# Two-layer hybrid block: attention, state-space scan, convolution, gated feed-forward layers

A Trainium2 kernel in raw Bass, and a series of changes to it. Each change is traced through the code, then its result is given.

The kernel keeps the residual `H` in SBUF and runs a list of `unit` calls: each streams a weight block from DRAM through the `RAW` slots, multiplies on TensorE into PSUM banks, and calls an evacuation function such as `ev_k2` or `ev_pg`. Side generators (`conv31`, `layer_norm`, `dup_k2`, `attn2` and others) are interleaved with the units, and `drain` runs them to their end. Each engine has its own queue, and every order between engines is a semaphore token: `act` and `dve` also wait on their own engine's count, which with `LAG = 1` means the completion of the preceding instruction. Many buffers share bytes (`SX2b`, `PT2b` and `SCMb` lie over `Z0`, `Z1`, `TA` and `TB`), and the dictionary `rd` holds the token of the last access that a new writer must wait for.

## The inputs

The reference program's inputs, by name, type and shape:

~~~text
x: float32 [1, 256, 2048]
p: float32 [1, 1, 256, 256]
positions: int32 [1, 256]
g_mix: float32 [1, 2048]
w_in: float32 [1, 2048, 10784]
conv_w: float32 [1, 4, 3072]
conv_b: float32 [1, 3072]
dt_bias: float32 [1, 32]
a_log: float32 [1, 32]
d_skip: float32 [1, 32]
g_ssd: float32 [1, 2048]
sinks: float32 [1, 16]
w_attn_br: float32 [1, 1024, 2048]
w_ssd_br: float32 [1, 2048, 2048]
w_o: float32 [1, 2048, 2048]
g_ffn: float32 [1, 2048]
w_gate: float32 [1, 2048, 5632]
w_up: float32 [1, 2048, 5632]
w_down: float32 [1, 5632, 2048]
g_ple: float32 [1, 2048]
w_ple_gate: float32 [1, 2048, 2048]
w_ple_proj: float32 [1, 256, 2048]
g_final: float32 [2048]
rel_bias_2: float32 [32, 16]
mix_norm_g_2: float32 [1, 2048]
w_in_2: float32 [1, 2048, 4656]
cmp_pos_2: float32 [1, 2, 32, 64]
cmp_w1_2: float32 [1, 2, 2048, 64]
cmp_w2_2: float32 [1, 2, 64, 64]
conv_w_2: float32 [1, 31, 1024]
conv_b_2: float32 [1, 1024]
conv_ln_g_2: float32 [1, 1024]
conv_ln_b_2: float32 [1, 1024]
w_out_2: float32 [1, 2048, 2048]
ffn_norm_g_2: float32 [1, 2048]
w_up_2: float32 [1, 2048, 11264]
ffn_conv_w_2: float32 [1, 3, 11264]
ffn_conv_b_2: float32 [1, 11264]
w_down_2: float32 [1, 5632, 2048]
final_norm_g_2: float32 [2048]
~~~

## The kernel

This version passes the check below. Parts that the changes do not touch are left out, as marked.

~~~python
from collections import deque
import numpy as np
import concourse.bass as bass
from concourse import mybir
F32 = mybir.dt.float32
F32R = mybir.dt.float32r
I32 = mybir.dt.int32
ALU = mybir.AluOpType
ACT = mybir.ActivationFunctionType
AXX = mybir.AxisListType.X
P = 128
T = 256
D = 2048
KD = D // P
FFN = 5632
NEG = -1e30
NSUB = 4
NRAW = 6
NHL = 4
LEAD = 3
LAG = 1
MATS = ["ident", "rot", "dup0", "dup1", "rdup0", "rdup1", "triu", "negT", "ones", "anti"]
VECS = [("g_mix", 16), ("cw", 96), ("cb", 24), ("g_ssd", 16), ("dsk", 16), ("g_ffn", 16), ("g_ple", 16),
        ("g_fin", 16), ("gm2", 16), ("cw2", 248), ("cb2", 8), ("lng", 8), ("lnb", 8), ("gf2", 16),
        ("fcw", 264), ("fcb", 88), ("gfin2", 16), ("invf", 1)]
VOFF = {}
_o = 0
for _n, _w in VECS:
    VOFF[_n] = (_o, _w)
    _o += _w
NVEC = _o
class Queues:
    def __init__(self, sems):
        self.sems = sems
        self.q = {k: [] for k in ("pe", "act", "dve", "pool", "sp")}
        self.count = {k: 0 for k in sems}
        self.seen = {}
# ... lines 38 to 52 left out
    def run(self, eng, e):
        for item in self.q[eng]:
            if item[0] == "wait":
                e.wait_ge(item[1], item[2])
            else:
                _, fn, sem, by = item
                ins = fn(e)
                if sem is not None:
                    ins.then_inc(sem, by)
class Side:
    def __init__(self):
        self.todo, self.live, self.width = deque(), [], 1
    def extend(self, gens):
        self.todo.extend(gens)
# ... lines 67 to 77 left out
    def drain(self):
        while self.todo or self.live:
            self.step()
class Acts:
    def __init__(self, tensor, base, n):
        self.t, self.base, self.n = tensor, base, n
        self.ready = [None] * n
        self.read = None
    def hi(self, k):
        return self.t[:, self.base + k, 0:T]
    def lo(self, k):
        return self.t[:, self.base + k, T:2 * T]
def hybrid_block_kernel(nc, a, out):
    names = ["pe", "act", "dve", "pool"]
    sems = {n: nc.alloc_semaphore(f"s_{n}") for n in names}
    for i in range(NRAW):
        sems[f"w{i}"] = nc.alloc_semaphore(f"s_w{i}")
    for n in ("cm", "mk", "p1", "p2", "cv", "row", "pos", "x0", "x1", "x2", "x3", "c33", "ohc", "rel", "bmw", "bmr", "p", "w1k", "w1v", "w2c", "out"):
        sems[n] = nc.alloc_semaphore(f"s_d_{n}")
    Q = Queues(sems)
    BASE = 16512
    top = [BASE]
    def place(name, shape, dt=F32, at=None):
        n = 4
        for s in shape[1:]:
            n *= s
        if at is None:
            at = top[0]
            top[0] += (n + 31) // 32 * 32
        return nc.alloc_sbuf_tensor_at(name, shape, dt, offset=at)
    RAW = [place(f"raw{i}", [P, NSUB, 256]) for i in range(NRAW)]
    WH = [place(f"wh{i}", [P, NSUB, 256], F32R) for i in range(NHL)]
    WL = [place(f"wl{i}", [P, NSUB, 256], F32R) for i in range(NHL)]
# ... lines 111 to 116 left out
    H = place("H", [P, 16, T])
    M9 = place("M9", [P, len(MATS), P])
    CV = place("CV", [P, NVEC])
    RB = [place("RB0", [P, T + 2]), place("RB1", [P, T + 2])]
    SQA = place("SQA", [P, 2, T])
    at_z = top[0]
    Z = [place("Z0", [P, 2, 286]), place("Z1", [P, 2, 286])]
    TA = place("TA", [P, 2, T])
    TB = place("TB", [P, 2, T])
    TC = place("TC", [P, 2, T])
    ROW = place("ROW", [P, 80])
    NAT = place("NAT", [P, 8, 2, 32])
    at_nat = top[0] - 2048
    W2 = nc.alloc_sbuf_tensor_at("W2C", [64, 2, 64], F32, offset=at_nat)
    GAT = nc.alloc_sbuf_tensor_at("GAT", [P, 2, 48], F32, offset=at_nat + 1024)
    CBI = place("CBI", [P, 30, 16])
    SM = place("SM", [P, 64])
    G12 = place("G12", [P, 16])
    assert top[0] <= 229368, top[0]
    XS = place("XS", [P, 16, T], at=at_ch)
    MG = place("MG", [P, 16, T], at=at_ch + 16384)
    QT = place("QT", [P, 8, T], at=at_ch + 16384)
    KDU = place("KDU", [P, 4, T], at=at_ch + 24576)
    VN = place("VN", [P, 2, T], at=at_ch + 28672)
    KT1 = place("KT1", [P, 2, T], at=at_ch + 30720)
    sc = at_big + 16384
    BCT = place("BCT", [P, 8, T], at=sc)
    COS = place("COS", [P, T], at=sc + 8192)
    SIN = place("SIN", [P, T], at=sc + 9216)
# ... lines 146 to 148 left out
    RO = place("RO", [P, 2, 2, T], at=sc + 18432)
    PI = place("PI", [P, T], I32, at=sc + 22528)
    XD = place("XD", [P, 2, 512], at=sc + 8192)
    XDS = place("XDS", [P, 512], at=sc + 12288)
    STG = place("STG", [P, 512], at=sc + 14336)
    BNC = place("BNC", [P, 3, P], at=sc + 16384)
    DEC = [place(f"DEC{i}", [P, 4, P], at=sc + 17920 + 2048 * i) for i in range(2)]
    CXE = [place(f"CXE{i}", [P, 4, P], at=sc + 22016 + 2048 * i) for i in range(2)]
    ECS = place("ECS", [P, 4, P], at=sc + 26112)
    C33 = place("C33", [33, 400], at=at_big)
    OHC = place("OHC", [33, 3840], at=sc + 12288)
    RV = place("RV", [16, 384], at=at_big + 2048)
    BM = place("BM", [P, 16, T], at=at_ch)
# ... lines 162 to 165 left out
    VC = place("VC", [15, T], at=bg + 4096)
    KDC = place("KDC", [P, 4, 15], at=bg + 5120)
    SX2 = [place("SX2a", [P, 2, 384], at=bg + 5376), place("SX2b", [P, 2, 384], at=at_z)]
    PT2 = [place("PT2a", [P, 2, 384], at=bg + 8448), place("PT2b", [P, 2, 384], at=at_z + 4576)]
    SCM = [place("SCMa", [P, 2, 2, 15], at=bg + 11520), place("SCMb", [P, 2, 2, 15], at=at_z + 3072)]
    BLK = place("BLK", [P, 32, 30], at=bg + 5376)
    KTC = place("KTC", [P, 2, T], at=bg + 9216)
    PSC = place("PSC", [P, 2, 32], at=bg + 11264)
    GCM = place("GCM", [64, 60], at=bg + 11776)
    GTM = place("GTM", [64, 60], at=bg + 12032)
    W1 = [place("W1K", [P, 32, 64], at=at_ah), place("W1V", [P, 32, 64], at=at_ah + 8192)]
    BMR = place("BMR", [P, 16, T], at=at_ah + 16384)
    CC = [place(f"CC{i}", [P, T], at=at_ah + (8 + i) * 2048 + 1024) for i in range(8)]
    PPT = place("PPT", [P, 2, T], at=at_ch)
    PHL = place("PHL", [P, 2, 512], F32R, at=at_ch + 2048)
    PR = place("PR", [P, 16, T], at=at_ch + 8192)
    PS = nc.alloc_psum_tensor("PS", [P, 8, 512], F32)
    scratch = nc.dram_tensor("bias_rows", [16, 384], F32).ap()
    def mat(n):
        return M9[:, MATS.index(n), :]
    def vec(n, i=0, w=1):
        o = VOFF[n][0] + i
        return CV[:, o:o + w]
    def pe(fn, *w, inc=False):
        return Q.put("pe", fn, w, "pe" if inc else None)
    def act(fn, *w):
        return Q.put("act", fn, (*w, ("act", Q.count["act"] + 1 - LAG)), "act")
    def dve(fn, *w):
        return Q.put("dve", fn, (*w, ("dve", Q.count["dve"] + 1 - LAG)), "dve")
    def pool(fn, *w):
        return Q.put("pool", fn, w, "pool")
    def load(eng, name, dst, src, *w):
        return Q.put(eng, lambda e: e.dma_start(dst, src), w, name, 16)
    def mm(o, l, r, start=True, stop=True):
        return lambda e: e.matmul(o, l, r, start=start, stop=stop, skip_group_check=True)
    def tr(o, i, ident):
        return lambda e: e.transpose(o, i, ident)
    def tt(o, x, y, op):
        return lambda e: e.tensor_tensor(o, x, y, op)
    def ts(o, x, s1, s2, o0, o1=None):
        if o1 is None:
            return lambda e: e.tensor_scalar(o, x, s1, None, o0)
        return lambda e: e.tensor_scalar(o, x, s1, s2, o0, o1)
    def stt(o, x, s, y, o0, o1):
        return lambda e: e.scalar_tensor_tensor(out=o, in0=x, scalar=s, in1=y, op0=o0, op1=o1)
    def af(o, x, f, **k):
        return lambda e: e.activation(o, x, f, **k)
    def cp(o, x):
        return lambda e: e.tensor_copy(o, x)
    ADD, SUB, MUL, MAX, MIN = ALU.add, ALU.subtract, ALU.mult, ALU.max, ALU.min
    def two(ap):
        return ap.unsqueeze(1).broadcast_to([ap.shape[0], 2, ap.shape[1]])
    def last(ap, n):
        return ap.unsqueeze(ap.ndim).broadcast_to(list(ap.shape) + [n])
    def bank(b):
        return PS[:, b, :].rearrange("p (m t) -> p m t", m=2)
    free = {b: None for b in range(8)}
    rd = {}
    def f32(ap):
        return ap.bitcast(F32)
    def split_to(dst, k, v, tok, scale=1.0, *w):
        hi = act(af(dst.hi(k), v, ACT.Copy, scale=scale), tok, *w)
        lo = dve(stt(dst.lo(k), v, scale, f32(dst.hi(k)), MUL, SUB), hi, tok, *w)
        dst.ready[k] = lo
        return lo
    units = []
    def unit(w, row0, nk, c0, rhs, evac, nc_=256, natural=False, gens=(), before=None, mid=None,
             banks=(0, 1, 2), pace=1):
        units.append(dict(w=w, row0=row0, nk=nk, c0=c0, rhs=rhs, evac=evac, nc=nc_, nat=natural,
                          gens=list(gens), before=before, mid=mid, banks=banks, pace=pace))
# ... lines 236 to 246 left out
        def fetch(s):
            u, k, n = subs[s]
            r0 = u["row0"] + k * P
            src = u["w"][r0:r0 + n * P, u["c0"]:u["c0"] + u["nc"]].rearrange("(t p) n -> p t n", p=P)
            tok = load("sp", f"w{s % NRAW}", RAW[s % NRAW][:, 0:n, 0:u["nc"]], src, rawfree.get(s - NRAW))
            hilo[s] = tok
# ... lines 253 to 330 left out
    def drain(_=None):
        side.drain()
    class Norm:
        def __init__(self, i, n, eps):
            self.i, self.n, self.eps = i, n, eps
            self.tok = None
            self.first = True
# ... lines 338 to 346 left out
        def finish(self, b=7):
# ... lines 348 to 360 left out
            return self.tok
        def rb(self):
            return RB[self.i][:, 0:T]
        def rn(self, c):
            return RB[self.i][:, T + c:T + c + 1]
# ... lines 366 to 377 left out
    def clear_pads(*w):
        for i in range(2):
            pads[i] = pool(lambda e, i=i: e.memset(Z[i][:, :, 0:30], 0.0), *w)
    clear_pads()
    sinks, dtb, alog = ROW[:, 0:16], ROW[:, 16:48], ROW[:, 48:80]
    NSK = SM[:, 0:16]
# ... lines 384 to 386 left out
    def start():
# ... lines 388 to 398 left out
        BIGM = 12582912.0
# ... lines 400 to 432 left out
    def ev_q(i):
        def f(b, tok):
            o = QT[:, 2 * i:2 * i + 2, :]
            v = dve(stt(o, bank(b), 0.125, two(N1.rb()), MUL, MUL), tok, N1.tok)
            st1["q"][i] = v
            return v
        return f
# ... lines 440 to 451 left out
    def ev_k(b, tok):
        v = dve(tt(KT1[:, :, :], bank(b), two(N1.rb()), MUL), tok, N1.tok)
        st1["k"] = v
        return v
# ... lines 456 to 467 left out
    def ev_v(b, tok):
        for c in range(2):
            v = act(af(VN[:, c, :], PS[:, b, c * T:(c + 1) * T], ACT.Copy, scale=N1.rn(c)), tok, N1.tok)
        st1["v"] = v
        return v
    AT = Acts(BIGt, 0, 8)
    def attn1(t):
# ... lines 475 to 478 left out
        for hh in range(2):
            q, k = QT[hh * 64:hh * 64 + 64, t, :], KDU[hh * 64:hh * 64 + 64, j, :]
            pe(mm(PS[:, S0 + hh, 0:128], q[:, 0:128], k[:, 0:128]), st1["q"][t // 2], st1["kd"][j], free[S0], free[S0 + 1])
            tok = pe(mm(PS[:, S0 + hh, 128:384], q[:, 128:256], k[:, 0:256]), inc=True)
        v = dve(tt(SX[:, :, :], PS[:, S0:S0 + 2, 0:384], two(MK1[:, :]), ADD), tok, mkt, rd.get(kx))
        free[S0] = free[S0 + 1] = v
        NM, DEN, ES, RC = (SM[:, 16 + 16 * u + 4 * i:20 + 16 * u + 4 * i].rearrange("p (h b) -> p h b", b=2) for i in range(4))
# ... lines 486 to 520 left out
    def n_(i):
        return NAT[:, i, :, :]
    DT, AN, NCS, DSE = n_(0), n_(1), n_(2), n_(3)[:, 0, :]
    def ev_dt(b, tok):
        x, ax, e_, s_, q_, w_ = DT, n_(4), n_(5), n_(6), n_(7), AN
        for c in range(2):
            v = dve(stt(x[:, c, :], PS[:, b, c * 32:(c + 1) * 32], N1.rn(c), dtb, MUL, ADD), tok, N1.tok, rowt)
        fr = v
        v = dve(ts(ax, x, -1.0, None, MUL), v)
        v = dve(tt(ax, ax, x, MAX), v)
        s = act(af(e_, ax, ACT.Exp, scale=-1.0), v)
        v = dve(ts(s_, e_, 2.0, None, ADD), s)
        v = dve(lambda e: e.reciprocal(s_, s_), v)
        v = dve(tt(s_, s_, e_, MUL), v)
        v = dve(tt(q_, s_, s_, MUL), v)
        v = dve(ts(w_, q_, 1.0 / 17, 1.0 / 15, MUL, ADD), v)
        for c in (13, 11, 9, 7, 5, 3, 1):
            v = dve(tt(w_, w_, q_, MUL), v)
            v = dve(ts(w_, w_, 1.0 / c, None, ADD), v)
        v = dve(tt(w_, w_, s_, MUL), v)
        v = dve(ts(x, x, 0.0, None, MAX), v)
        v = dve(stt(x, w_, 2.0, x, MUL, ADD), v)
        v = dve(stt(AN, x, -1.0, alog.unsqueeze(1).broadcast_to([P, 2, 32]), MUL, MUL), v, st1["aex"])
        st1["dt"] = v
        return fr
    def cums():
        o = PS[:, 7, :]
        for c in range(2):
            pe(mm(o[:, c * 32:(c + 1) * 32], mat("triu"), AN[:, c, :]), st1["dt"], free[7])
        tok = pe(mm(o[:, 64:96], mat("ones"), AN[:, 0, :]), inc=True)
        yield
        v = dve(ts(NCS, o[:, 0:64].rearrange("p (c h) -> p c h", c=2), -1.0, None, MUL), tok)
        v = dve(tt(DSE, o[:, 64:96], NCS[:, 0, :], ADD), v)
        free[7] = v
        st1["cs"] = act(af(DSE, DSE, ACT.Exp), v)
        yield
    xbc_ready = [None] * 12
    def ev_xbc(i):
        def f(b, tok):
            z = Z[i % 2]
            fr = v = dve(tt(z[:, :, 30:286], bank(b), two(N1.rb()), MUL), tok, N1.tok, pads[i % 2], rd.get(f"Z{i % 2}"))
            for k in range(4):
                w = v
                for m in range(2):
                    c = 2 * i + m
                    x = z[:, m, 27 + k:27 + k + T]
                    if k == 0:
                        v = dve(ts(TA[:, m, :], x, vec("cw", 4 * c), vec("cb", c), MUL, ADD), w, rd.get("TA"))
                    else:
                        v = dve(stt(TA[:, m, :], x, vec("cw", 4 * c + k), TA[:, m, :], MUL, ADD), w)
            s = act(af(TB[:, :, :], TA[:, :, :], ACT.Tanh, scale=0.5), v, rd.get("TB"))
            v = dve(stt(TC[:, :, :], TB[:, :, :], 1.0, TA[:, :, :], ADD, MUL), s, rd.get("TC"))
            rd["TB"] = v
            dst = XS[:, 2 * i:2 * i + 2, :] if i < 8 else BCT[:, 2 * (i - 8):2 * (i - 8) + 2, :]
            xbc_ready[i] = rd["TC"] = act(af(dst, TC[:, :, :], ACT.Copy, scale=0.5), v)
            return fr
        return f
    y_ready = [None] * 8
    def ssd(g):
        rdy = [xbc_ready[2 * g], xbc_ready[2 * g + 1], xbc_ready[8 + g // 2], xbc_ready[10 + g // 2], st1["cs"]]
        Bt, Ct = BCT[:, g, :], BCT[:, 4 + g, :]
        for c in range(2):
            for i in range(4):
                tok = pe(tr(PS[:, 3 + c, i * P:(i + 1) * P], XS[:, 4 * g + i, c * P:(c + 1) * P], mat("ident")),
                         *rdy, free[3], free[4], inc=True)
# ... lines 586 to 629 left out
        for n in range(4):
# ... lines 631 to 642 left out
            for i in range(2):
                tile = 4 * g + 2 * hf + i
                y = XS[:, tile, c * P:(c + 1) * P]
                v = dve(stt(y, y, vec("dsk", tile), PS[:, 6, i * P:(i + 1) * P], MUL, ADD), tok)
            free[6] = v
            if c == 1:
# ... lines 649 to 660 left out
    def ev_ga(i):
        def f(b, tok):
            v = dve(tt(TA[:, :, :], bank(b), two(N1.rb()), MUL), tok, rd.get("TA"))
            rd["TA"] = s = act(af(MG[:, 2 * i:2 * i + 2, :], TA[:, :, :], ACT.Tanh, scale=0.5), v)
            mg[i] = s
            return v
        return f
    def ev_oa(i):
        def f(b, tok):
            o = MG[:, 2 * i:2 * i + 2, :]
            mg[i] = dve(stt(o, o, 1.0, bank(b), ADD, MUL), tok, mg[i])
            return mg[i]
        return f
# ... lines 674 to 677 left out
    YH = Acts(BIGt, 0, 16)
    N2 = Norm(1, D, 1e-5)
    def ev_z(i):
        def f(b, tok):
            z = Z[i % 2][:, :, 30:286]
            fr = v = dve(tt(z, bank(b), two(N1.rb()), MUL), tok)
            s = act(af(TA[:, :, :], z, ACT.Tanh, scale=0.5), v, rd.get("TA"))
            v = dve(stt(TA[:, :, :], TA[:, :, :], 1.0, z, ADD, MUL), s)
            v = dve(stt(TC[:, :, :], TA[:, :, :], 0.5, XS[:, 2 * i:2 * i + 2, :], MUL, MUL), v, rd.get("TC"),
                    y_ready[i])
            N2.add(TC[:, :, :], v)
            for m in range(2):
                k = 2 * i + m
                rd["TC"] = act(af(YH.hi(k), TC[:, m, :], ACT.Copy, scale=vec("g_ssd", k)), v, AT.read, st1["ssd"])
                YH.ready[k] = dve(stt(YH.lo(k), TC[:, m, :], vec("g_ssd", k), f32(YH.hi(k)), MUL, SUB), rd["TC"],
                                  AT.read, st1["ssd"])
            return fr
        return f
    def before_z():
        drain()
        st1["ssd"] = rd["XD"]
    for i in range(8):
        unit(w_in, 0, 16, 1536 + 256 * i, U1, ev_z(i), before=before_z if i == 0 else None)
    GSB = XS
    gs = [None] * 8
    def ev_gs(i):
        def f(b, tok):
            v = dve(tt(TA[:, :, :], bank(b), two(N1.rb()), MUL), tok, rd.get("TA"))
            rd["TA"] = gs[i] = act(af(GSB[:, 2 * i:2 * i + 2, :], TA[:, :, :], ACT.Tanh, scale=0.5), v)
            return v
        return f
    for i in range(8):
        unit(w_in, 0, 16, 8736 + 256 * i, U1, ev_gs(i), mid=N2.finish if i == 0 else None)
    MH = Acts(AHt, 0, 16)
    def ev_os(i):
        def f(b, tok):
            s_ = slice(2 * i, 2 * i + 2)
            fr = v = dve(tt(TA[:, :, :], bank(b), two(N2.rb()), MUL), tok, N2.tok, rd.get("TA"))
            v = dve(stt(TA[:, :, :], GSB[:, s_, :], 1.0, TA[:, :, :], ADD, MUL), v, gs[i])
            v = dve(tt(TA[:, :, :], TA[:, :, :], MG[:, s_, :], ADD), v)
            for m in range(2):
                split_to(MH, 2 * i + m, TA[:, m, :], v, 0.5, U1.read)
            rd["TA"] = MH.ready[2 * i + 1]
            return fr
# ... lines 722 to 724 left out
    def ev_h(i, nxt=None, norms=(), prev=lambda: None):
        def f(b, tok):
            h = H[:, 2 * i:2 * i + 2, :]
            fr = v = dve(tt(h, h, bank(b), ADD), tok, rd.get("H"))
            if nxt is not None:
                finish_h(i, v, nxt, norms, prev())
            return fr
        return f
    def finish_h(i, v, nxt, norms, pw):
        h = H[:, 2 * i:2 * i + 2, :]
        dst, gv = nxt
        for m in range(2):
            k = 2 * i + m
            s = act(af(dst.hi(k), H[:, k, :], ACT.Copy, scale=gv(k)), v, pw)
            dst.ready[k] = dve(stt(dst.lo(k), H[:, k, :], gv(k), f32(dst.hi(k)), MUL, SUB), s, pw)
        for n in norms:
            n.add(h, v)
# ... lines 742 to 745 left out
    def mhw():
        return MH.ready[15]
    WIDE = (0, 1, 2, 3, 4)
    def ffn(wg, gcol, wu, ucol, wd, fin, norm, evg, evu, last_h, free0, between=None):
        fr = free0
        for half in range(2):
            A = Acts(BIGt, 0, 22)
# ... lines 753 to 762 left out
    def evg1(half, i, A):
        def f(b, tok):
            z = Z[i % 2][:, :, 30:286]
            fr = v = dve(tt(z, bank(b), two(N3.rb()), MUL), tok, N3.tok)
            s = act(af(TA[:, :, :], z, ACT.Tanh, scale=0.5), v, rd.get("TA"))
            rd["g"] = dve(stt(TA[:, :, :], TA[:, :, :], 1.0, z, ADD, MUL), s)
            return fr
        return f
    def evu1(half, i, A, fr_):
        def f(b, tok):
            fr = v = dve(tt(TC[:, :, :], bank(b), two(N3.rb()), MUL), tok, rd.get("TC"), N3.tok)
            v = dve(tt(TC[:, :, :], TC[:, :, :], TA[:, :, :], MUL), v, rd["g"])
            for m in range(2):
                split_to(A, 2 * i + m, TC[:, m, :], v, 0.5, fr_())
            rd["TC"] = A.ready[2 * i + 1]
            return fr
# ... lines 779 to 781 left out
    PH = Acts(PHL, 0, 2)
    pr = [None] * 8
    def load_p():
        pt = load("pool", "p", PPT[:, :, :], a["pT"].rearrange("(t p) n -> p t n", p=P), F1.read)
        for k in range(2):
            split_to(PH, k, PPT[:, k, :], pt, 1.0, F1.read)
    def ev_pp(i):
        def f(b, tok):
            pr[i] = act(af(PR[:, 2 * i:2 * i + 2, :], bank(b), ACT.Copy), tok, F1.read)
            return pr[i]
        return f
    def p_units():
        units[-2]["mid"] = load_p
        for i in range(8):
            unit(a["w_ple_proj"], 0, 2, 256 * i, PH, ev_pp(i), banks=WIDE)
# ... lines 797 to 801 left out
    def ev_pg(i):
        def f(b, tok):
            h = H[:, 2 * i:2 * i + 2, :]
            fr = v = dve(tt(TA[:, :, :], bank(b), two(N4.rb()), MUL), tok, N4.tok, rd.get("TA"))
            s = act(af(TA[:, :, :], TA[:, :, :], ACT.Tanh, scale=0.5), v)
            v = dve(stt(TC[:, :, :], TA[:, :, :], 1.0, PR[:, 2 * i:2 * i + 2, :], ADD, MUL), s, pr[i], rd.get("TC"))
            rd["TA"] = v
            v = dve(stt(h, TC[:, :, :], 0.5, h, MUL, ADD), v, rd.get("H"))
            finish_h(i, v, (U2, lambda k: G12[:, k:k + 1]), [], A1.read)
            N5.add(h, v)
            for m in range(2):
                s = act(af(TB[:, m, :], H[:, 2 * i + m, :], ACT.Square, scale=vec("g_fin", 2 * i + m)), v, rd["TB"])
            if i == 0:
                rd["TB"] = sqb[0] = dve(cp(SQB, TB[:, :, :]), s)
            else:
                rd["TB"] = sqb[0] = dve(tt(SQB, SQB, TB[:, :, :], ADD), s, sqb[0])
            return fr
        return f
    SQB = Z[1][:, :, 30:286]
    for i in range(8):
        unit(a["w_ple_gate"], 0, 16, 256 * i, P1H, ev_pg(i), mid=N4.finish if i == 0 else None, banks=WIDE)
    st2 = {"q": [None] * 4, "kd": {}, "v": {}}
    RX = RB[0]
    RU = RB[1]
    def join():
        t5 = N5.finish(7)
        o = PS[:, 6, :]
        pe(mm(o[:, 0:T], mat("ones"), SQB[:, 0, :], True, False), sqb[0], free[6])
        pe(mm(o[:, 0:T], mat("ones"), SQB[:, 1, :], False, True))
        for c in range(2):
            pe(mm(o[:, T + c:T + c + 1], SQB[:, 0, c * P:(c + 1) * P], mat("ones")[:, 0:1], False, False))
            t = pe(mm(o[:, T + c:T + c + 1], SQB[:, 1, c * P:(c + 1) * P], mat("ones")[:, 0:1], False, True), inc=True)
        rd["SQB"] = t
        yield
        ta = TA[:, :, :].rearrange("p a b -> p (a b)")[:, 0:T + 2]
        v = dve(tt(ta, RX[:, :], RX[:, :], MUL), t5, rd.get("TA"))
        v = dve(stt(ta, o[:, 0:T + 2], 1.0 / D, ta, MUL, MUL), v, t)
        free[6] = v
        v = dve(ts(ta, ta, 1e-6, None, ADD), v)
        s = act(af(ta, ta, ACT.Sqrt), v)
        v = dve(lambda e: e.reciprocal(ta, ta), s)
        N6.tok = dve(tt(RU[:, :], ta, RX[:, :], MUL), v)
        for k in range(16):
            v = dve(stt(H[:, k, :], H[:, k, :], vec("g_fin", k), RX[:, 0:T], MUL, MUL), t5, U2.ready[15])
        st2["x"] = v
        rd["TA"] = v
        st2["bmr"] = load("pool", "bmr", BMR[:, :, :], bass.AP(scratch.tensor, 0, [[1, P], [384, 16], [1, T]]), st1["bmw"],
                          P1H.read)
        w1 = a["cmp_w1"]
        for kv in range(2):
            src = w1[kv].rearrange("(l d) e -> d l e", d=64)
            for hp in range(2):
                st2[f"w1{kv}"] = load("pool", "w1k" if kv == 0 else "w1v", W1[kv][hp * 64:hp * 64 + 64, :, :], src,
                                      P1H.read)
        st2["w2"] = load("pool", "w2c", W2[:, 0:2, :], a["cmp_w2"].rearrange("k d e -> d k e"), P1H.read)
        yield
    def turn_bias():
        for i in range(4):
            for b in range(2):
                h = 4 * i + 2 * b
                tok = pe(mm(PS[:, 3 + b, :], mat("anti"), BMR[:, h:h + 2, :]), st2["bmr"], free[3 + b], inc=True)
            rd["CC"] = tok
            yield
            for b in range(2):
                h = 4 * i + 2 * b
                s = act(af(BM[:, h:h + 2, :], bank(3 + b), ACT.Copy), tok, st2["x"])
                free[3 + b] = s
        st2["bm"] = s
        yield
    w_in2 = a["w_in_2"]
    def ev_cmp(kv):
        def f(b, tok):
            v = dve(tt(KTC[:, :, :], bank(b), two(N6.rb()), MUL), tok, N6.tok, rd.get("KTC"))
            blk = BLK[:, :, :].rearrange("p l (t n) -> p l t n", t=2)
            pos = a_pos[kv]
            for t in range(2):
                base = KTC[:, t, :]
                fr2 = dve(tt(blk[:, :, t, :],
                             bass.AP(KTC, t * T, [[2 * T, P], [1, 32], [16, 15]]),
                             last(pos, 15), ADD), v, rd.get("BLK"), *st2["pos"])
            rd["BLK_w"] = fr2
            return v
        return f
    a_pos = [None, None]
    def compress(kv):
        bd = BLK[:, :, :]
        for hp in range(2):
            for l in range(32):
                tok = pe(mm(PS[0:64, 3 + hp, 0:30], W1[kv][hp * 64:hp * 64 + 64, l, :],
                            bd[hp * 64:hp * 64 + 64, l, :], l == 0, l == 31),
                         rd["BLK_w"], st2[f"w1{kv}"], free[3], free[4], inc=l == 31)
        rd["BLK"] = rd["KTC"] = tok
        gv = GTM[:, :].rearrange("p (h n) -> p h n", h=2)
        v = dve(cp(gv, PS[0:64, 3:5, 0:30]), tok, rd.get("GTM"))
        free[3] = free[4] = v
        s = act(af(GCM[:, :], GTM[:, :], ACT.Tanh, scale=0.5), v, rd.get("GCM"))
        v = dve(stt(GCM[:, :], GCM[:, :], 1.0, GTM[:, :], ADD, MUL), s)
        v = dve(ts(GCM[:, :], GCM[:, :], 0.5, None, MUL), v)
        yield
        if kv == 0:
            for hh in range(2):
                tok = pe(mm(PS[hh * 64:hh * 64 + 64, 5, 0:60], W2[:, 0, :], GCM[:, :]), v, st2["w2"], free[5], inc=True)
            o = KDC[:, :, :].rearrange("p (t h) n -> p t h n", h=2)
            x = PS[:, 5, 0:60].rearrange("p (h t n) -> p t h n", h=2, t=2)
            for t in range(2):
                v = dve(cp(o[:, t], x[:, t]), tok, rd.get("KDC"))
            st2["kdc"] = free[5] = v
        else:
            for t in range(2):
                for hp in range(2):
                    c = (2 * t + hp) * 64
                    g = GCM[:, hp * 30 + t * 15:hp * 30 + t * 15 + 15]
                    tok = pe(mm(PS[0:15, 5, c:c + 64], g, W2[:, 1, :]), v, free[5], inc=True)
            st2["vc"] = free[5] = dve(cp(VC[:, :], PS[0:15, 5, 0:T]), tok)
        rd["GCM"] = tok
        st2["w1read"] = tok
        yield
    def ev_k2(br):
        def f(b, tok):
            z = Z[br][:, :, 30:286]
            rd["k2"] = dve(tt(z, bank(b), two(N6.rb()), MUL), tok, N6.tok, rd.get("SQB"))
            return rd["k2"]
        return f
    def dup_k2(br):
        z = Z[br][:, :, 30:286]
        for t in range(2):
            b = 5 + t
            for hp in range(2):
                tok = pe(mm(PS[:, b, hp * T:(hp + 1) * T], mat(f"dup{hp}"), z[:, t, :]), rd["k2"], free[b], inc=True)
        rd["SX21"] = tok
        yield
        for t in range(2):
            b = 5 + t
            v = dve(cp(KD2[:, br, 2 * t:2 * t + 2, :], bank(b)), tok, st2["x"])
            free[b] = v
        st2["kd"][br] = v
        yield
    def ev_v2(br):
        def f(b, tok):
            for c in range(2):
                v = act(af(VN2[:, br, c, :], PS[:, b, c * T:(c + 1) * T], ACT.Copy, scale=RU[:, T + c:T + c + 1]),
                        tok, N6.tok, A1.read)
            st2["v"][br] = v
            return v
        return f
    def ev_q2(i):
        def f(b, tok):
            st2["q"][i] = dve(stt(Q2[:, 2 * i:2 * i + 2, :], bank(b), 0.125, two(N6.rb()), MUL, MUL), tok, N6.tok,
                              st2["x"])
            return st2["q"][i]
        return f
    def ev_gate(b, tok):
        for c in range(2):
            v = dve(ts(GAT[:, c, :], PS[:, b, c * 48:(c + 1) * 48], RU[:, T + c:T + c + 1], None, MUL), tok, N6.tok)
        s = act(af(GAT[:, :, :], GAT[:, :, :], ACT.Tanh, scale=0.5), v)
        st2["gate"] = dve(ts(GAT[:, :, :], GAT[:, :, :], 0.5, 0.5, MUL, ADD), s)
        return v
    MX = Acts(AHt, 0, 16)
    def ev_ca(i):
        def f(b, tok):
            rd["ca"] = dve(tt(TC[:, :, :], bank(b), two(N6.rb()), MUL), tok, N6.tok, rd.get("TC"))
            return rd["ca"]
        return f
    cvin = [None] * 4
    SCC = SQA
    def ev_cg(i):
        def f(b, tok):
            z = Z[i % 2]
            fr = v = dve(tt(TA[:, :, :], bank(b), two(N6.rb()), MUL), tok, rd.get("TA"))
            s = act(af(TA[:, :, :], TA[:, :, :], ACT.Tanh, scale=0.5), v)
            v = dve(stt(TC[:, :, :], TA[:, :, :], 1.0, TC[:, :, :], ADD, MUL), s, rd["ca"])
            v = dve(ts(z[:, :, 30:286], TC[:, :, :], 0.5, None, MUL), v, rd.get(f"Z{i % 2}"),
                    rd.get("SQB") if i else None, pads[i % 2])
            rd["TC"] = v
            cvin[i] = v
            return fr
        return f
    def conv31(i):
        z = Z[i % 2]
        v = cvin[i]
        for k in range(31):
            w = v
            for m in range(2):
                c = 2 * i + m
                x = z[:, m, k:k + T]
                o = CC[c][:, :]
                if k == 0:
                    v = dve(ts(o, x, vec("cw2", 31 * c), vec("cb2", c), MUL, ADD), w, P1H.read, rd["CC"])
                else:
                    v = dve(stt(o, x, vec("cw2", 31 * c + k), o, MUL, ADD), w)
            if k % 8 == 7:
                yield
        for m in range(2):
            c = 2 * i + m
            if c == 0:
                v = dve(cp(SCC[:, 0, :], CC[c][:, :]), v, rd.get("SQA"))
            else:
                v = dve(tt(SCC[:, 0, :], SCC[:, 0, :], CC[c][:, :], ADD), v)
        rd["scc"] = v
        yield
    def layer_norm():
        tok = pe(mm(PS[:, 7, 0:T], mat("ones"), SCC[:, 0, :]), rd["scc"], free[7], inc=True)
        yield
        mean = TA[:, 0, :]
        v = dve(ts(mean, PS[:, 7, 0:T], 1.0 / 1024, None, MUL), tok, rd.get("TA"))
        free[7] = v
        for c in range(8):
            x = CC[c][:, :]
            v1 = dve(tt(x, x, mean, SUB), v)
            s = act(af(TB[:, c % 2, :], x, ACT.Square), v1, rd.get("TB"), rd.get(f"TB{c % 2}"))
            if c == 0:
                v2 = dve(cp(SCC[:, 0, :], TB[:, 0, :]), s, tok)
            else:
                v2 = dve(tt(SCC[:, 0, :], SCC[:, 0, :], TB[:, c % 2, :], ADD), s, v2)
            rd[f"TB{c % 2}"] = v2
        tok = pe(mm(PS[:, 7, 0:T], mat("ones"), SCC[:, 0, :]), v2, free[7], inc=True)
        yield
        rs = TA[:, 1, :]
        v = dve(ts(rs, PS[:, 7, 0:T], 1.0 / 1024, 1e-6, MUL, ADD), tok)
        free[7] = v
        s = act(af(rs, rs, ACT.Sqrt), v)
        v0 = dve(lambda e: e.reciprocal(rs, rs), s)
        for c in range(8):
            x = CC[c][:, :]
            z = TC[:, c % 2, :]
            v = dve(tt(x, x, rs, MUL), v0)
            v = dve(ts(x, x, vec("lng", c), vec("lnb", c), MUL, ADD), v)
            s = act(af(TB[:, c % 2, :], x, ACT.Tanh, scale=0.5), v, rd[f"TB{c % 2}"])
            v = dve(stt(z, TB[:, c % 2, :], 1.0, x, ADD, MUL), s, rd.get("TC"), rd.get(f"TC{c % 2}"))
            rd[f"TB{c % 2}"] = v
            rd[f"TC{c % 2}"] = split_to(MX, 8 + c, z, v, 0.5)
        rd["TA"] = rd["TC"] = rd["TB"] = rd["PT21"] = rd["TC1"]
        rd["SQA"] = tok
        yield
    def attn2(t):
        j = t // 2
        u = t % 2
        S0, OB, SX, PT, SC = (3, 6)[u], (5, 2)[u], SX2[u], PT2[u], SCM[u]
        kx, kp, kc = f"SX2{u}", f"PT2{u}", f"SCM{u}"
        NM, DEN, RC = (SM[:, 16 + 16 * u + 4 * i:20 + 16 * u + 4 * i].rearrange("p (h b) -> p h b", b=2) for i in range(3))
        first = [True, True]
        for br in range(2):
            for hh in range(2):
                q, k = Q2[hh * 64:hh * 64 + 64, t, :], KD2[hh * 64:hh * 64 + 64, br, j, :]
                pe(mm(PS[:, S0 + hh, 0:128], q[:, 0:128], k[:, 0:128]), st2["q"][t // 2], st2["kd"][br], free[S0],
                   free[S0 + 1])
                tok = pe(mm(PS[:, S0 + hh, 128:384], q[:, 128:256], k[:, 0:256]), inc=True)
# ... lines 1049 to 1060 left out
            for hh in range(2):
                v = dve(tt(RC[:, hh, :], RC[:, hh, :], GAT[:, :, 3 * (2 * t + hh) + 1 + br], MUL), v, st2["gate"])
            for hh in range(2):
                for b, c0, c1_ in ((0, 0, 128), (1, 128, 384)):
# ... lines 1065 to 1075 left out
            for hh in range(2):
                vv = [VN2[:, br, c, j * 64:(j + 1) * 64] for c in range(2)]
                pe_wait = (s, st2["v"][br], free[OB])
                pe(mm(PS[hh * 64:hh * 64 + 64, OB, 0:P], vv[0], PT[:, hh, 0:128], first[hh], False), *pe_wait)
                first[hh] = False
                pe(mm(PS[hh * 64:hh * 64 + 64, OB, P:2 * P], vv[0], PT[:, hh, 128:256], False, False))
                tok = pe(mm(PS[hh * 64:hh * 64 + 64, OB, P:2 * P], vv[1], PT[:, hh, 256:384], False, False), inc=True)
            rd[kp] = tok
        for hh in range(2):
            for b in range(2):
                tok = pe(mm(PS[:, S0 + hh, b * 15:(b + 1) * 15], Q2[hh * 64:hh * 64 + 64, t, b * P:(b + 1) * P],
                            KDC[hh * 64:hh * 64 + 64, j, :]), st2["kdc"], free[S0], free[S0 + 1], inc=True)
        cb = CBI[:, :, :].rearrange("p (b n) h -> p b n h", b=2)
        for hh in range(2):
            v = dve(tt(SC[:, hh, :, :], PS[:, S0 + hh, 0:30].rearrange("p (b n) -> p b n", b=2),
                       cb[:, :, :, 2 * t + hh], ADD), tok, rd.get(kc))
        free[S0] = free[S0 + 1] = v
        v = dve(lambda e: e.tensor_reduce(NM, SC[:, :, :, :], AXX, MAX), v)
# ... lines 1094 to 1098 left out
        v = dve(lambda e: e.reciprocal(RC, DEN), v)
        v1 = dve(ts(NM, NM, -1e29, None, ALU.is_gt), v1)
        v = dve(tt(RC, RC, NM, MUL), v, v1)
        for hh in range(2):
# ... lines 1103 to 1108 left out
            for b in range(2):
                tok = pe(tr(PS[0:15, S0 + hh, b * P:(b + 1) * P], SC[:, hh, b, :], mat("ident")), v1, free[S0 + hh],
                         inc=True)
        rd[kc] = tok
        s = act(af(PT[0:15, :, 0:256], PS[0:15, S0:S0 + 2, 0:256], ACT.Copy), tok, rd.get(kp))
        free[S0] = free[S0 + 1] = s
        yield
        for hh in range(2):
            for b in range(2):
                tok = pe(mm(PS[hh * 64:hh * 64 + 64, OB, b * P:(b + 1) * P], VC[0:15, j * 64:(j + 1) * 64],
                            PT[0:15, hh, b * P:(b + 1) * P], False, True), s, st2["vc"], inc=True)
        rd[kp] = tok
        free[OB] = split_to(MX, t, PS[:, OB, 0:T], tok, 1.0, st2["w1read"])
        yield
    def load_pos():
        post_ = load("pool", "p1", PSC[0:64, :, :], a["cmp_posT"], A1.read)
        post2 = load("pool", "p2", PSC[64:128, :, :], a["cmp_posT"], A1.read)
        st2["pos"] = (post_, post2)
        a_pos[0], a_pos[1] = PSC[:, 0, :], PSC[:, 1, :]
    def pre_cmp():
        load_pos()
        for _ in join():
            pass
    for i in range(4):
        unit(w_in2, 0, 16, 2608 + 256 * i, U2, ev_ca(i), mid=pre_cmp if i == 0 else None,
             gens=[turn_bias()] if i == 0 else ())
        unit(w_in2, 0, 16, 3632 + 256 * i, U2, ev_cg(i), before=drain if i == 0 else None, gens=[conv31(i)])
    for br in range(2):
        unit(w_in2, 0, 16, 1536 + 512 * br, U2, ev_k2(br), before=drain,
             gens=([layer_norm()] if br == 0 else []) + [dup_k2(br)])
        unit(w_in2, 0, 16, 1792 + 512 * br, U2, ev_v2(br), natural=True)
    unit(w_in2, 0, 16, 1024, U2, ev_cmp(0), before=drain, gens=[compress(0)])
    unit(w_in2, 0, 16, 1280, U2, ev_cmp(1), before=drain, gens=[compress(1)])
# ... lines 1142 to 1145 left out
    class View:
        def __init__(self, src, k0):
            self.s, self.k0 = src, k0
            self.read = None
        @property
        def ready(self):
            return self.s.ready[self.k0:]
        def hi(self, k):
            return self.s.hi(self.k0 + k)
        def lo(self, k):
            return self.s.lo(self.k0 + k)
    def ev_add(i):
        h = H[:, 2 * i:2 * i + 2, :]
        return lambda b, tok: dve(tt(h, h, bank(b), ADD), tok, st2["x"])
    MXC, MXA = View(MX, 8), View(MX, 0)
    for i in range(8):
        unit(a["w_out_2"], 1024, 8, 256 * i, MXC, ev_add(i), banks=(0, 1))
    F2 = Acts(CHt, 0, 16)
    N7 = Norm(0, D, 1e-6)
    for i in range(8):
        unit(a["w_out_2"], 0, 8, 256 * i, MXA, ev_h(i, (F2, lambda k: vec("gf2", k)), [N7], lambda: attn_done()),
             before=drain if i == 0 else None,
             mid=(lambda: clear_pads(MX.ready[7], rd["SX21"], rd["PT21"], rd["SCM1"])) if i == 0 else None)
    def attn_done():
        return MX.ready[7]
    def conv3(z, o, col, v, *w):
        first = [act(af(o[:, m, :], z[:, m, 28:28 + T], ACT.Identity, scale=vec("fcw", 3 * (col + m)),
                        bias=vec("fcb", col + m)), v, *w) for m in range(2)]
        for k in (1, 2):
            for m in range(2):
                x = z[:, m, 28 + k:28 + k + T]
                v = dve(stt(o[:, m, :], x, vec("fcw", 3 * (col + m) + k), o[:, m, :], MUL, ADD), first[m])
        return v
    def evg2(half, i, A):
        def f(b, tok):
            fr = v = dve(tt(Z[0][:, :, 30:286], bank(b), two(N7.rb()), MUL), tok, N7.tok, rd.get("Z0"), pads[0])
            v = conv3(Z[0], TA, 44 + 2 * (11 * half + i), v, rd.get("TA"))
            s = act(af(TB[:, :, :], TA[:, :, :], ACT.Tanh, scale=0.5), v, rd.get("TB"))
            rd["g"] = rd["TB"] = dve(stt(TA[:, :, :], TB[:, :, :], 1.0, TA[:, :, :], ADD, MUL), s)
            return fr
        return f
    def evu2(half, i, A, fr_):
        def f(b, tok):
            fr = v = dve(tt(Z[1][:, :, 30:286], bank(b), two(N7.rb()), MUL), tok, N7.tok, rd.get("Z1"), pads[1])
            v = conv3(Z[1], TC, 2 * (11 * half + i), v, rd.get("TC"))
            v = dve(tt(TC[:, :, :], TC[:, :, :], TA[:, :, :], MUL), v, rd["g"])
            for m in range(2):
                split_to(A, 2 * i + m, TC[:, m, :], v, 0.5, fr_())
            rd["TC"] = A.ready[2 * i + 1]
            return fr
        return f
    N8 = Norm(1, D, 1e-6)
    def ev_fin(i):
        def f(b, tok):
            h = H[:, 2 * i:2 * i + 2, :]
            v = dve(tt(h, h, bank(b), ADD), tok)
            N8.add(h, v)
            return v
        return f
    ffn(a["w_up_2"], FFN, a["w_up_2"], 0, a["w_down_2"], F2, N7, evg2, evu2, ev_fin, lambda: MXA.read)
    run_stream(start())
    N8.finish()
    outv = out.rearrange("(t p) n -> p t n", p=P)
    for i in range(8):
        for k in (2 * i, 2 * i + 1):
            v = dve(stt(H[:, k, :], H[:, k, :], vec("gfin2", k), N8.rb(), MUL, MUL), N8.tok)
        load("sp", "out", outv[:, 2 * i:2 * i + 2, :], H[:, 2 * i:2 * i + 2, :], v)
    Q.q["sp"].append(("wait", sems["out"], Q.count["out"]))
    with nc.Block() as block:
        @block.sync
        def _(e):
            Q.run("sp", e)
        @block.gpsimd
        def _(e):
            Q.run("pool", e)
        @block.scalar
        def _(e):
            Q.run("act", e)
        @block.vector
        def _(e):
            Q.run("dve", e)
        @block.tensor
        def _(e):
            Q.run("pe", e)
def _cols(v):
    v = np.asarray(v)
    return v.reshape(-1, P).T
def _taps(w):
    w = np.asarray(w)
    k, c = w.shape
    return w.reshape(k, c // P, P).transpose(2, 1, 0).reshape(P, -1)
def _bucket(dist):
    n = np.maximum(dist, 0)
    nf = np.maximum(n, 1).astype(np.float32)
    large = 16 + (np.log(nf / np.float32(16)) / np.float32(np.log(8.0)) * np.float32(16)).astype(np.int32)
    return np.where(n < 16, n, np.minimum(large, 31))
# ... lines 1242 to 1283 left out
def kernel(**inputs):
# ... lines 1285 to 1315 left out
    for name, v in arrays.items():
        v = np.ascontiguousarray(v)
        feed[f"in_{name}"] = v
        args[name] = nc.dram_tensor(f"in_{name}", v.shape, mybir.dt.from_np(v.dtype), kind="ExternalInput").ap()
    out = nc.dram_tensor("out_T", (D, T), F32, kind="ExternalOutput").ap()
# ... lines 1321 to 1324 left out
~~~

## The check

Each version is built for the chip and then run in the instruction-level simulator with its race detector on. The run must end, and the outputs must be finite and agree with the reference within bounds. A version can fail by a data race (a PSUM bank conflict among them), a semaphore race, a deadlock, NaN or inf, wrong values, a read of memory that it has not written, or a refusal by the build. The simulator fills memory that was never written with NaN and refuses most reads of bytes that still belong to an earlier tile.

## Change 1, to the kernel above

~~~diff
--- before.py
+++ after.py
@@ -1030,7 +1030,7 @@
             v = dve(stt(z, TB[:, c % 2, :], 1.0, x, ADD, MUL), s, rd.get("TC"), rd.get(f"TC{c % 2}"))
             rd[f"TB{c % 2}"] = v
             rd[f"TC{c % 2}"] = split_to(MX, 8 + c, z, v, 0.5)
-        rd["TA"] = rd["TC"] = rd["TB"] = rd["PT21"] = rd["TC1"]
+        rd["TA"] = rd["TC"] = rd["TB"] = v
         rd["SQA"] = tok
         yield
     def attn2(t):
@@ -1121,8 +1121,8 @@
         free[OB] = split_to(MX, t, PS[:, OB, 0:T], tok, 1.0, st2["w1read"])
         yield
     def load_pos():
-        post_ = load("pool", "p1", PSC[0:64, :, :], a["cmp_posT"], A1.read)
-        post2 = load("pool", "p2", PSC[64:128, :, :], a["cmp_posT"], A1.read)
+        post_ = load("pool", "p1", PSC[0:64, :, :], a["cmp_posT"], rd.get("TB"))
+        post2 = load("pool", "p2", PSC[64:128, :, :], a["cmp_posT"], rd.get("TB"))
         st2["pos"] = (post_, post2)
         a_pos[0], a_pos[1] = PSC[:, 0, :], PSC[:, 1, :]
     def pre_cmp():
~~~

The change makes `layer_norm` end with `v` as the token for `rd["TA"]`, `rd["TC"]` and `rd["TB"]`, stops setting `rd["PT21"]` there, and makes the loads in `load_pos` wait on `rd.get("TB")` instead of `A1.read`. Two things are to be checked: whether the loads into `PSC` start only after the last reads of `A1`, and whether `attn2` first writes `PT2b` only after `layer_norm` has finished with `TA` and `TB`.

Every `ev_pg(i)` calls `finish_h(i, v, (U2, lambda k: G12[:, k:k + 1]), [], A1.read)`, whose two `dve` instructions per call wait on `pw`, that is `A1.read`. The token in `rd["TB"]` comes from a later `dve`, the copy or add of `TB` into `SQB`. `dve` appends `("dve", Q.count["dve"] + 1 - LAG)`, so with `LAG = 1` each Vector instruction waits for its predecessor. `rd["TB"]` therefore lies behind `A1.read`, and both loads start after it.

`PT2b` covers `at_z` + 4576 to + 7648. `TA` occupies 4608 to 6656 and `TB` starts at 6656, so it overlays all of `TA` and 992 bytes of `TB`. The last read of `rs` in `TA` is `tt(x, x, rs, MUL)` for `c` = 7. The last read of `TB` is the `stt` that gives `v`, and the `hi` of the final `split_to` waits on `v`.

`act` chains to its predecessor as `dve` does. No unit up to `ev_cmp(1)` carries `attn2`, and `before=drain` queues `layer_norm` in full first, so any ScalarE or VectorE write of `PT2b` follows those reads. The final `split_to` still reads `TC` after `v`; the next writer of `TC` in the printed lines, the ACT start of `conv3` in `evu2`, also waits on the `dve` that fills `Z[1]`, which with `LAG = 1` stands behind the `lo` of `c` = 7.

Verdict: it passes the check.

Result: the version passed the check.

## Change 2, on top of change 1

~~~diff
--- before.py
+++ after.py
@@ -883,6 +883,7 @@
             return v
         return f
     a_pos = [None, None]
+    PSC = TB[:, 0, 0:64].rearrange("p (k l) -> p k l", k=2)
     def compress(kv):
         bd = BLK[:, :, :]
         for hp in range(2):
@@ -1030,7 +1031,7 @@
             v = dve(stt(z, TB[:, c % 2, :], 1.0, x, ADD, MUL), s, rd.get("TC"), rd.get(f"TC{c % 2}"))
             rd[f"TB{c % 2}"] = v
             rd[f"TC{c % 2}"] = split_to(MX, 8 + c, z, v, 0.5)
-        rd["TA"] = rd["TC"] = rd["TB"] = v
+        rd["TA"] = rd["TC"] = rd["TB"] = rd["PT21"] = rd["TC1"]
         rd["SQA"] = tok
         yield
     def attn2(t):
~~~

The change rebinds `PSC` to the first 64 columns of `TB[:, 0, :]` and restores the closing assignment of `layer_norm`, which sets `rd["PT21"]` and uses `rd["TC1"]`. Two things are to be checked: whether the loads in `load_pos` start only after the last reads of `TB` in `ev_pg`, and whether the loaded positions are still in `TB` when `ev_cmp` reads them.

In each `ev_pg(i)` ACT squares go into `TB`, and the last `dve` to read them is the copy or add into `SQB`; its token becomes `rd["TB"]`. `load_pos` is called from `pre_cmp`, the `mid` of the first unit that reads `U2`, whose chunk 15 `ev_pg(7)` writes. The loads wait on the eighth of those tokens, so they do start after the last read of `TB` in `ev_pg`.

`PSC` is now columns 0 to 63 of `TB[:, 0, :]`: 0 to 31 for `a_pos[0]`, 32 to 63 for `a_pos[1]`. The `ev_k2(0)` unit carries `layer_norm()`, and `before=drain` on `ev_k2(1)` finishes it ahead of `ev_cmp(0)`. For `c` = 0, 2, 4 and 6, `layer_norm` writes all 256 columns of `TB[:, 0, :]` twice, with `ACT.Square` and `ACT.Tanh`. These writes come after the loads have landed: they stand behind `conv31`, which waits through `rd["CC"]` on `st2["bmr"]`, a later load of the Pool queue. By the Trainium skill's page "DMA: Bandwidth & Descriptors", all 16 engines post an increment for a DMA issued from GpSimd, and each increment lands after that engine's earlier writes.

`ev_cmp` then waits on `*st2["pos"]`, which counts only the arrival of the loads. What it adds through `last(pos, 15)` is the tanh of chunk 6, not the positions. `BLK`, and with it `KDC` and `VC`, come out finite but wrong.

Verdict: it gives wrong values.

Result: the version gave wrong values.

~~~text
output 0 (1, 256, 2048): relative error 7.085e-02 (under 2e-2 is asked for); farthest at (0, 204, 744): 9.918384552001953 for -1.3123987913131714
~~~

## Change 3, on top of change 1

~~~diff
--- before.py
+++ after.py
@@ -883,6 +883,7 @@
             return v
         return f
     a_pos = [None, None]
+    PSC = TB[:, 0, 0:64].rearrange("p (k l) -> p k l", k=2)
     def compress(kv):
         bd = BLK[:, :, :]
         for hp in range(2):
@@ -918,17 +919,17 @@
         yield
     def ev_k2(br):
         def f(b, tok):
-            z = Z[br][:, :, 30:286]
-            rd["k2"] = dve(tt(z, bank(b), two(N6.rb()), MUL), tok, N6.tok, rd.get("SQB"))
+            x = (TA, TC)[br]
+            rd["k2"] = dve(tt(x[:, :, :], bank(b), two(N6.rb()), MUL), tok, N6.tok, rd.get(("TA", "TC")[br]))
             return rd["k2"]
         return f
     def dup_k2(br):
-        z = Z[br][:, :, 30:286]
+        z = (TA, TC)[br]
         for t in range(2):
             b = 5 + t
             for hp in range(2):
                 tok = pe(mm(PS[:, b, hp * T:(hp + 1) * T], mat(f"dup{hp}"), z[:, t, :]), rd["k2"], free[b], inc=True)
-        rd["SX21"] = tok
+        rd[("TA", "TC")[br]] = tok
         yield
         for t in range(2):
             b = 5 + t
~~~

The change rebinds `PSC` to the first 64 columns of `TB[:, 0, :]` and moves the buffers of `ev_k2` and `dup_k2` from `Z0` and `Z1` to `TA` and `TC`, with matching `rd` keys. Two things are to be checked: whether `TA` still holds the result of `ev_k2(0)` when `dup_k2(0)` reads it, and whether `TB` still holds the positions when `ev_cmp` reads them.

`ev_k2(0)` has DVE write `TA[:, :, :]` and keeps the token in `rd["k2"]`; it does not update `rd["TA"]`. Its unit carries the list `layer_norm()`, `dup_k2(0)`, and `Side` takes from a deque with `width` 1. So `layer_norm` is queued between the write and the read. It puts `mean` into `TA[:, 0, :]` and `rs` into `TA[:, 1, :]`, the latter by `ts`, Sqrt and `reciprocal`.

The matmuls of `dup_k2(0)` wait on `rd["k2"]`, older than all of that, and on `free[5]` and `free[6]`. In the printed lines the newest DVE result that PE has waited for is `v2`, taken by the second matmul of `layer_norm`. That covers `mean`, so `t` = 0 reads `mean` instead of keys, in order. It does not cover `rs`: the read of `TA[:, 1, :]` for `t` = 1 has no order against the `reciprocal`. This is a data race on `TA`.

`TB` fails too: `layer_norm` writes all of `TB[:, 0, :]` for even `c`, over the positions in columns 0 to 63. `ev_cmp` reads them only after `dup_k2(0)`, so the race is met first.

Verdict: it fails with a data race.

Result: the version failed with a data race.

~~~text
RaceCondition: Single-core race (core 0)
READ(TA_74) without proper synchronization with prior op WRITE(TA_74) which is DVE instruction #1662, but this READ is only synchronized with DVE instructions through #1659.
Prior Instruction I-13060 : DVE Reciprocal wait:S[s_dve]>=1661 out=[dt.float32@TA_74_set+256:[[512, 128], [1, 256]]] in=[dt.float32@TA_74_set+256:[[512, 128], [1, 256]]]  update:S[s_dve]++1
Current Instruction I-31442 :  PE Matmult out=[dt.float32@PS_set+3072:[[4096, 128], [1, 256]]] in=[dt.float32@TA_74_set+256:[[512, 128], [1, 256]], dt.float32@M9_67_set+256:[[1280, 128], [1, 128]]] start_tensor_calc=True stop_tensor_calc=True tile_size=(128, 128) tile_position=(0, 0)  update:S[s_pe]++1
~~~
